# A change to a kernel

A Trainium2 kernel in Tile. Each change is traced through the code before it is run; then its result is given, and at the end why.

## The inputs

From the reference program:

~~~python
D_MODEL = 1024
BATCH = 1
SEQ = 256
DEPTH = 2
D_MIX = 2 * D_MODEL
SSD_WIDTH = D_MIX // 2
SSD_HEAD_DIM = 64
SSD_HEADS = SSD_WIDTH // SSD_HEAD_DIM
SSD_GROUPS = 2
SSD_STATE = 64
SSD_CONV = 4
SSD_CHUNK = 128
D_XBC = SSD_WIDTH + 2 * SSD_GROUPS * SSD_STATE
D_SSD_IN = SSD_WIDTH + D_XBC + SSD_HEADS
MLSTM_WIDTH = D_MIX // 4
MLSTM_HEAD_DIM = 128
MLSTM_HEADS = MLSTM_WIDTH // MLSTM_HEAD_DIM
MLSTM_CONV = 4
MLSTM_CHUNK = 128
D_MLSTM_IN = 2 * MLSTM_WIDTH + 2 * MLSTM_HEADS
RWKV_WIDTH = D_MIX // 4
RWKV_HEAD_DIM = 64
RWKV_HEADS = RWKV_WIDTH // RWKV_HEAD_DIM
RWKV_DECAY_RANK = 64
RWKV_AAA_RANK = 64
RWKV_GATE_RANK = 128
D_RWKV_IN = 3 * RWKV_WIDTH + RWKV_DECAY_RANK + RWKV_AAA_RANK + RWKV_GATE_RANK
D_IN = D_SSD_IN + D_MLSTM_IN + D_RWKV_IN
D_FF = 2816
FFN_HALF = 0.5
EPS = 1e-6
RWKV_GN_EPS = 64e-5
_first_inputs = first_inputs
_narrow_inputs = first_inputs
DEPTH_2 = 1
ATTN_WIDTH = D_MODEL // 2
CONV_WIDTH = D_MODEL - ATTN_WIDTH
HEAD_DIM = 64
CONV_K = 3
def setup_inputs(seed=0):
    out = dict(first_inputs(seed))
    for name, value in second_inputs(seed + 1).items():
        if name != "x":
            out[name + "_2"] = value
    return out
def setup_inputs(seed=0):
    import zlib
    import numpy as np
    out = dict(_drawn_inputs(seed))
    spreads = {}
    factors = {}
    for name, (base, spread) in spreads.items():
        noise = np.random.default_rng([zlib.crc32(name.encode()), seed]).standard_normal(out[name].shape)
        drawn = base * np.exp(spread * noise) if base else spread * noise
        out[name] = jnp.asarray(drawn.astype(out[name].dtype))
    for name, factor in factors.items():
        out[name] = (out[name] * factor).astype(out[name].dtype)
    return out
~~~

## The kernel

This version passes the check below. Parts that the changes do not touch are left out, as marked.

~~~python
import math
import re
from contextlib import ExitStack
import concourse.bass as bass
import concourse.tile as tile
from concourse import mybir
F32 = mybir.dt.float32
F32R = mybir.dt.float32r
I32 = mybir.dt.int32
AF = mybir.ActivationFunctionType
OP = mybir.AluOpType
AX = mybir.AxisListType
PSUM = bass.MemoryType.PSUM
T = 256
D = 1024
DT = D // 128
FF = 2816
FT = FF // 128
LAYERS = 2
EPS = 1e-6
GN_EPS = 64e-5
DECAY = math.exp(-0.5)
NEG = -1e30
RING = 31
CB = 7
NB = 4
NR = 6
CHAIN = 1.0
WARM = 2
ADA = ((0,), (1,), (2, 3), (4, 5))
ADA_FROM = 4
ADA_BUFS = 3
ADA_AHEAD = 2
AHEAD = 1
GD_AHEAD = 1
BOOST = (1, 1, 1, 1, 1)
DENSE = 0.34
W_OUT = ((("rwkv0", "rwkv1"), (12, 13, 14, 15)), (("ssd",), (0, 1, 2, 3, 4, 5, 6, 7)), (("mlstm",), (8, 9, 10, 11)))
IN_PAIRS = "k0 r0 v0 r2 k2 v2 xb8 xb0 dtg xb2 xb4 xb6 z0 z2 z4 xm0 z6 xm2 o0 o2".split()
IN_TILES = ["wa", "gl"] + [n for p in IN_PAIRS for n in ((p,) if p == "dtg" else (p, f"{p[:-1]}{int(p[-1]) + 1}"))]
IN_INDEX = {n: i for i, n in enumerate(IN_TILES)}
N_BLOCKS = LAYERS * (2 * (2 * FT * DT + FT * DT) + len(IN_TILES) * DT + 16 * DT) \
    + (24 * DT + DT * DT + 2 * FT * DT + FT * DT)
N_CHUNKS = N_BLOCKS // CB
PARAMS = []
# ... lines 46 to 53 left out
PCOL = {}
# ... lines 55 to 58 left out
N_PCOLS = _n
CONSTS = [("ident", 128), ("causal", 128), ("notcausal", 128), ("amask", 256), ("half16", 2), ("low16", 2), ("ident16", 256),
          ("seg64", 256), ("seg128", 256), ("segneg", 256), ("half", 2), ("blk2", 128), ("sign", 1)]
CCOL = {}
# ... lines 63 to 66 left out
N_CCOLS = _n
def _program(tc, a, order, dbg=None):
    nc = tc.nc
    es = ExitStack()
    dbg = dbg or (lambda name, ap: None)
    V, S, G, PE = nc.vector, nc.scalar, nc.gpsimd, nc.tensor
    def pool(name, bufs=1, **kw):
        return es.enter_context(tc.tile_pool(name=name, bufs=bufs, **kw))
# ... lines 75 to 79 left out
    x = const.tile([128, DT, T], F32, name="x")
    par = const.tile([128, N_PCOLS], F32, name="par")
    cst = const.tile([128, N_CCOLS], F32, name="cst")
    n0 = PCOL["mix_norm0"]
    nc.sync.dma_start(par[:, :n0], a["par"][:, :n0])
    ones = const.tile([128, 1], F32, name="ones")
    V.memset(ones, 1.0)
    mhalf = const.tile([128, 1], F32, name="mhalf")
    V.memset(mhalf, -0.5)
    S.activation(const.tile([128, 1], F32, name="table"), ones, AF.Silu)
    warm = act.tile([128, 512], F32, name="tmp", bufs=2)
    V.memset(warm, 0.0)
    p = ps.tile([128, 512], F32, name="st")
    for _ in range(WARM):
        PE.matmul(p, warm[:, 0:128], warm, start=True, stop=True)
    def P(name, j=0, n=1):
        c = PCOL[name] + j
        return par[:, c:c + n]
    def C(name, j=0, n=None):
        c = CCOL[name] + j
        return cst[:, c:c + (dict(CONSTS)[name] - j if n is None else n)]
    ident = C("ident")
    chunks, raws = {}, {}
    def fetch(ci):
        if ci not in raws and ci < N_CHUNKS:
            raws[ci] = wp.tile([128, CB * 128], F32, name="raw", bufs=NR)
            nc.sync.dma_start(raws[ci], a["ws"][ci])
    def chunk(ci):
        if ci in chunks or ci >= N_CHUNKS:
            return
        fetch(ci)
        raw = raws[ci]
        hi = wp.tile([128, CB * 128], F32R, name="whi", bufs=NB)
        lo = wp.tile([128, CB * 128], F32R, name="wlo", bufs=NB)
        with tc.high_priority(AHEAD):
            S.copy(hi, raw)
            V.tensor_sub(lo, raw, hi.bitcast(F32))
        chunks[ci] = (hi, lo)
    def block(mat, l, k, m):
        i = len(order)
        order.append((mat, l, k, m))
        ci, b = divmod(i, CB)
        for c in range(ci, ci + NB):
            chunk(c)
        for c in range(ci, ci + NR):
            fetch(c)
        hi, lo = chunks[ci]
        if b == CB - 1:
            del chunks[ci - 1 if ci - 1 in chunks else ci]
        return hi[:, b * 128:b * 128 + 128], lo[:, b * 128:b * 128 + 128]
    def mm(p, blk, xh, xl, start, stop):
        h, lo = block(*blk)
        PE.matmul(p, h, xh, start=start, stop=False, skip_group_check=True)
        PE.matmul(p, h, xl, start=False, stop=False, skip_group_check=True)
        PE.matmul(p, lo, xh, start=False, stop=stop, skip_group_check=True)
    def bank():
        return ps.tile([128, 2, T], F32, name="d", bufs=3)
    def dense(p, mat, l, m, K, xs, k0=0):
        for k in range(K):
            mm(p, (mat, l, k0 + k, m), xs[0][:, k], xs[1][:, k], k == 0, k == K - 1)
    def dense2(mat, l, ms, K, xs):
        p = bank()
        for i, m in enumerate(ms):
            dense(p[:, i], mat, l, m, K, xs)
        return p
    def group(mat, l, ms, K, xs, lead):
        pp = [bank(), bank()]
        def step(i, m, k):
            mm(pp[i // 2][:, i % 2], (mat, l, k, m), xs[0][:, k], xs[1][:, k], k == 0 and i % 2 == 0, k == K - 1)
        for i, m in enumerate(ms):
            for k in range(lead):
                step(i, m, k)
        for k in range(lead, K):
            for i, m in enumerate(ms):
                step(i, m, k)
        return pp
    def shift_pair(shift):
        xg = [later.tile([128, DT, T + 2], F32R, name=f"xg{n}") for n in "hl"]
        s2 = shift.unsqueeze(2).to_broadcast([128, DT, 2])
        split(s2, *(t[:, :, T:] for t in xg))
        return xg
    def shift_group(mat, ms, K, xs, lead):
        pp = [mps() for _ in ms]
        steps = [(k, i) for i in range(len(ms)) for k in range(lead)] + \
            [(k, i) for k in range(lead, K) for i in range(len(ms))]
        for k, i in steps:
            mm(pp[i][:, :T + 2], (mat, 0, k, ms[i]), xs[0][:, k], xs[1][:, k], k == 0, k == K - 1)
        return pp
    def settle(p, dst, rb):
        V.tensor_mul(dst, p[:, :T], rb)
        col = act.tile([128, 1], F32, name="col", bufs=4)
        S.copy(col, p[:, T:T + 1])
        S.activation(dst, dst, AF.Identity, bias=col)
    def split(src, hi, lo):
        S.copy(hi, src)
        V.tensor_sub(lo, src, hi.bitcast(F32))
    def mps(shape=(128, 512), tag="m"):
        return ps.tile(list(shape), F32, name=tag, bufs=4 if tag == "m" else 1)
    def rsqrt(dst, m, n):
        G.tensor_tensor(dst, m, mhalf.to_broadcast([128, n]), op=OP.pow)
    def stat_cols(accs, width, eps, chain=False):
        n = len(accs)
        p = mps(tag="st")
        for i, q in enumerate(accs):
            us = q.shape[1]
            for u in range(us):
                for t in range(2):
                    PE.matmul(p[:, 2 * i + t:2 * i + t + 1], q[:, u, t * 128:t * 128 + 128], ones,
                              start=(i == u == t == 0), stop=(u == us - 1), skip_group_check=True)
        m = act.tile([128, 2, 4], F32, name="stm", bufs=2)
        def root(c0, c1):
            rsqrt(m[:, 1, c0:c1], m[:, 0, c0:c1], c1 - c0)
        if chain:
            r, v = m[:, 1, 0:2], m[:, 0, 2:4]
            V.tensor_scalar(m[:, 0, 0:2], p[:, 0:2], 1.0 / width, eps, op0=OP.mult, op1=OP.add)
            root(0, 2)
            V.tensor_mul(v, r, r)
            V.tensor_mul(v, v, p[:, 2:4])
            V.tensor_scalar(v, v, 1.0 / width, eps, op0=OP.mult, op1=OP.add)
            root(2, 4)
            V.tensor_mul(m[:, 1, 2:4], m[:, 1, 2:4], r)
        else:
            V.tensor_scalar(m[:, 0, :2 * n], p[:, :2 * n], 1.0 / width, eps, op0=OP.mult, op1=OP.add)
            root(0, 2 * n)
        return m[:, 1, 0:2 * n]
    def stat_rstd(accs, width, eps, chain=False):
        r = stat_cols(accs, width, eps, chain)
        n = len(accs)
        out = []
        p2 = mps(tag="st")
        for i in range(n):
            for t in range(2):
                c = 2 * i + t
                PE.transpose(p2[:, c * 128:c * 128 + 128], r[:, c:c + 1].to_broadcast([128, 128]), ident)
            rb = act.tile([128, T], F32, name="rb", bufs=2)
            S.copy(rb, p2[:, i * T:(i + 1) * T])
            out.append(rb)
        return out
    def big(dtype=F32R):
        return act.tile([128, DT, T], dtype, name="big", bufs=4)
    def pair():
        return big(), big()
    def tmp():
        return act.tile([128, 2, T], F32, name="tmp", bufs=2)
    def new_acc():
        return act.tile([128, 2, T], F32, name="acc", bufs=2)
    def add_square(acc, js, src, gain=None):
        own = js[0] < 2 or js == (7,)
        u = js[0] % 2
        a = acc[:, u:u + len(js)]
        sq = a if own else tmp()[:, :len(js)]
        if gain:
            for i, j in enumerate(js):
                S.activation(sq[:, i], src[:, i], AF.Square, scale=P(gain, j))
        else:
            S.activation(sq, src, AF.Square)
        if not own:
            V.tensor_add(a, a, sq)
        if js == (6,):
            V.tensor_add(a, a, acc[:, 1:2])
    OUTS = ((0, 1), (2, 3), (4, 5), (6,), (7,))
    def cut(t, js):
        return t[:, js[0]:js[-1] + 1]
    def gained(js, xg, gain):
        col = [P(gain, j) if isinstance(gain, str) else gain[:, j:j + 1] for j in js]
        for j, c in zip(js, col):
            S.activation(xg[0][:, j, :T], x[:, j], AF.Copy, scale=c)
        for j, c in zip(js, col):
            V.scalar_tensor_tensor(xg[1][:, j, :T], x[:, j], c, xg[0][:, j, :T].bitcast(F32),
                                   op0=OP.mult, op1=OP.subtract)
    def prep(js, acc, xg=None, gain=None):
        add_square(acc, js, cut(x, js))
        if xg is not None:
            gained(js, xg, gain)
    def normalize(rb, gain):
        xn = pair()
        for j in range(0, DT, 2):
            n = tmp()
            for i in (j, j + 1):
                V.scalar_tensor_tensor(n[:, i - j], x[:, i], P(gain, i), rb, op0=OP.mult, op1=OP.mult)
            split(n, xn[0][:, j:j + 2], xn[1][:, j:j + 2])
        return xn
    def ffn(l, which, acc, xg, next_gain):
        with tc.tile_pool(name=f"ffn{which}{l}", bufs=1) as fp:
            gu, dn = f"ffn{which}_w_gate_up", f"ffn{which}_w_down"
            rb, = stat_rstd([acc], D, EPS)
            xn = normalize(rb, f"ffn{which}_norm{l}")
            hh = fp.tile([128, FT, T], F32R, name="hh")
            hl = fp.tile([128, FT, T], F32R, name="hl")
            groups = ADA[2 * l + which - 1]
            n_ada = 8 * len(groups)
            for t in range(FT):
                if t in (0, 2):
                    pp = group(gu, l, (t, FT + t, t + 1, FT + t + 1), DT, xn if t else xg, 2 if t else 6)
                p = pp[t % 2] if t < 4 else dense2(gu, l, (t, FT + t), DT, xn)
                if (l, which, t) == (0, 1, 3):
                    nc.sync.dma_start(cst[:, 128:], a["cst"][:, 128:])
                s = fp.tile([128, T], F32, name="s", bufs=2)
                h = fp.tile([128, T], F32, name="h", bufs=2)
                if t < 2:
                    g2 = fp.tile([128, T], F32, name="g2", bufs=2)
                    V.tensor_mul(g2, p[:, 0], rb)
                    S.activation(s, g2, AF.Silu)
                    V.tensor_mul(s, s, rb)
                else:
                    S.activation(s, p[:, 0], AF.Silu)
                V.tensor_mul(h, s, p[:, 1])
                split(h, hh[:, t], hl[:, t])
                if (l, which, t) == (LAYERS - 1, 2, FT // 2):
                    nc.sync.dma_start(ab, a["abias"])
                if t == ADA_FROM:
                    stream = ada(fp, groups, h)
                while n_ada > 0 and n_ada * (FT - ADA_FROM) > 8 * len(groups) * (FT - 1 - t):
                    next(stream, None)
                    n_ada -= 1
            last = (l, which) == (LAYERS - 1, 2)
            acc = new_acc()
            if last:
                V.scalar_tensor_tensor(a1, mod_gain, 1.0, P("g_mix", 0, 16).rearrange("p (i j) -> p i j", i=2), op0=OP.add, op1=OP.mult)
                V.tensor_mul(a1[:, 0], a1[:, 0], P("final_norm", 0, 8))
                xg, next_gain = shift_pair(mod[:, 0:8]), a1[:, 0]
                acc2 = new_acc()
            else:
                xg = pair()
            for js in OUTS:
                p = dense2(dn, l, js, FT, (hh, hl))[:, :len(js)]
                V.scalar_tensor_tensor(cut(x, js), p, 0.5, cut(x, js), op0=OP.mult, op1=OP.add)
                prep(js, acc, xg, next_gain)
                if last:
                    add_square(acc2, js, cut(x, js), "final_norm")
        return ((acc, acc2) if last else acc), xg
    def conv_silu(p, raw, dst, w, b, js, taps):
        for i, j in enumerate(js):
            S.activation(dst[:, i], p[:, i], AF.Identity, bias=P(b, j), scale=P(w, j * taps + taps - 1))
        S.copy(raw, p)
        for i, j in enumerate(js):
            for k in range(taps - 2, -1, -1):
                d = taps - 1 - k
                V.scalar_tensor_tensor(dst[:, i, d:], raw[:, i, :T - d], P(w, j * taps + k), dst[:, i, d:],
                                       op0=OP.mult, op1=OP.add)
        S.activation(dst, dst, AF.Silu)
    def bc(ap, shape):
        return ap.to_broadcast(shape)
    def mixers(l, acc, xg):
        mx = ExitStack()
        mp = mx.enter_context(tc.tile_pool(name=f"mix{l}", bufs=1))
        def ring(*shape, dtype=F32):
            return mp.tile(list(shape), dtype, name="w2", bufs=RING)
        def weight(i):
            w = ring(128, 512)
            nc.sync.dma_start(w, a["small"][l, i])
            return w
        nka = mp.tile([128, 4], F32, name="nka")
        V.tensor_scalar(nka, P(f"k_a{l}", 0, 4), -1.0, None, op0=OP.mult)
        omm = mp.tile([128, 14], F32, name="omm")
        V.tensor_scalar(omm, P(f"mu{l}", 0, 14), -1.0, 1.0, op0=OP.mult, op1=OP.add)
        def shifted(src, dst, j):
            for i in range(2):
                S.activation(dst[:, i], src[:, i], AF.Copy, scale=omm[:, j + i:j + i + 1])
            raw = src
            if src.space == PSUM:
                raw = ring(128, 2, T)
                S.copy(raw, src)
            for i in range(2):
                V.scalar_tensor_tensor(dst[:, i, 1:], raw[:, i, :T - 1], P(f"mu{l}", j + i), dst[:, i, 1:],
                                       op0=OP.mult, op1=OP.add)
        def scaled(p):
            n = ring(128, 2, T)
            V.tensor_mul(n, p, bc(rb.unsqueeze(1), [128, 2, T]))
            return n
        rb, = stat_rstd([acc], D, EPS)
        xn = normalize(rb, f"mix_norm{l}")
        wagl = mp.tile([128, 2, T], F32, name="wagl")
# ... lines 353 to 358 left out
        def w_in(name):
# ... lines 360 to 383 left out
            elif kind == "z":
                if i == 0:
                    b["sz"] = big(F32)
                S.activation(b["sz"][:, i:i + 2], p, AF.Silu)
            else:
                if i == 8:
                    b["xs"] = big(F32)
                    b["bcT"] = ring(128, 2, T)
                dst = cut(b["xs"], js) if i < 8 else b["bcT"]
                conv_silu(p, ring(128, 2, T), dst, f"xb_w{l}", f"xb_b{l}", js, 4)
        nxt = []
        def w_out(js, ks, last):
            p = bank()[:, :len(js)]
            for u, j in enumerate(js):
                for i, k in enumerate(ks):
                    hi, lo = b["y", k]
                    mm(p[:, u], ("w_out", l, k, j), hi, lo, i == 0, i == len(ks) - 1)
            V.tensor_add(cut(x, js), cut(x, js), p)
            if last:
                if js[0] == 0:
                    nxt.extend((new_acc(), pair()))
                prep(js, *nxt, f"ffn2_norm{l}")
        work = [(n, (), DENSE * (8 if n == "dtg" else 16), lambda n=n: w_in(n)) for n in IN_PAIRS]
        for i, (need, ks) in enumerate(W_OUT):
# ... lines 408 to 444 left out
    def rwkv(l, hf, mp, ring, b):
        hp = (2 * hf, 2 * hf + 1)
        wagl, wu, gu = b["wagl"], b["wup"], b["gup"]
        if hf:
            yield "v0"
        def two(name):
            return P(f"{name}{l}", 2 * hf, 2)
# ... lines 452 to 465 left out
        S.activation(pin, lc, AF.Exp, scale=-DECAY)
        S.activation(pinv, lc, AF.Exp, scale=DECAY)
        S.activation(pex, sg, AF.Exp, scale=-DECAY)
        pc = mp.tile([128, 2, 4], F32, name="pc", bufs=2)
# ... lines 470 to 482 left out
        st = mp.tile([128, 2, 8], F32, name="kkst", bufs=2)
        V.tensor_scalar(st[:, 0], pst[:, :8], 1e-12, None, op0=OP.max)
        rsqrt(st[:, 1], st[:, 0], 8)
        wide = ring(128, 8, 64)
# ... lines 487 to 498 left out
        V.scalar_tensor_tensor(k2, sq, 1.0, k2, op0=OP.add, op1=OP.mult)
# ... lines 500 to 505 left out
        def slot(t, same):
            v = t.rearrange("p (g e) s i -> p g (e s) i", e=2)
            return v[:, :, 0:4:3, :] if same else v[:, :, 1:3, :]
        def c64(t):
            return t.rearrange("p (m e i) -> p m e i", m=2, e=2)
# ... lines 511 to 516 left out
        am = mp.tile([128, 4, 4, 128], F32, name="am", bufs=2)
# ... lines 518 to 528 left out
        UH = (slice(64, 128), slice(0, 64))
        KKS = (1, 0)
# ... lines 531 to 541 left out
        N, X = sub[:, 0], sub[:, 1]
# ... lines 543 to 547 left out
        rki = mp.tile([128, 2, 2], F32, name="rki", bufs=2)
# ... lines 549 to 555 left out
        bon = mp.tile([128, 8], F32, name="bon", bufs=2)
# ... lines 557 to 580 left out
        tmp = mp.tile([128, 64], F32, name="tmp16", bufs=2)
# ... lines 582 to 589 left out
        for dst, xv in ((Tm, X.rearrange("p i c -> p c i")), (TT, X)):
# ... lines 591 to 599 left out
        def abT(h, m, e):
            return am[UH[e], h, 2 * m + e, KKS[e] * 64:KKS[e] * 64 + 64]
        def g8(t):
            return t.rearrange("p (g i) -> p g i", g=8)
        for lev in range(2):
            Z = ring(128, 8, 64)
# ... lines 606 to 631 left out
        for c in range(4):
# ... lines 633 to 636 left out
            def h4(t):
                return t[:, w].rearrange("p (h i) -> p h i", h=4)
# ... lines 639 to 646 left out
            R = mp.tile([128, 4, 64], F32, name="R", bufs=2)
# ... lines 648 to 654 left out
            if c < 3:
# ... lines 656 to 659 left out
                sn = mp.tile([128, 2, 128], F32, name="S", bufs=2)
# ... lines 661 to 674 left out
        lst = mp.tile([128, 4, 8], F32, name="lst", bufs=2)
# ... lines 676 to 687 left out
        p, pb, pg = mps(), mps(), mps()
# ... lines 689 to 699 left out
        V.tensor_mul(o, o, pg.rearrange("p (h t) -> p h t", h=2))
        dbg(f"rw_y{l}_{hf}", o)
        yield 3.0
        publish(b, 12 + 2 * hf, o, ring)
        return f"rwkv{hf}"
    def publish(b, k, o, ring):
        yh, yl = ring(128, 2, T, dtype=F32R), ring(128, 2, T, dtype=F32R)
        split(o, yh, yl)
        for j in range(2):
            b["y", k + j] = yh[:, j], yl[:, j]
    def gates(l, mp, ring, b):
        yield "dtg"
        dg = b["dg"]
        e0, e1 = ring(128, 2, T), ring(128, 2, T)
        w = slice(0, 64)
        S.activation(e0[w, 0], dg[w], AF.Abs)
        S.activation(e0[w, 0], e0[w, 0], AF.Exp, scale=-1.0)
        V.tensor_scalar(e0[w, 1], e0[w, 0], 1.0, None, op0=OP.add)
        S.activation(e1[w, 0], e0[w, 1], AF.Ln)
        V.tensor_scalar(e1[w, 1], e0[w, 1], 1.0, None, op0=OP.subtract)
        V.tensor_sub(e0[w, 0], e0[w, 0], e1[w, 1])
        S.activation(e0[w, 1], e1[w, 0], AF.Exp, scale=-1.0)
        V.tensor_mul(e0[w, 0], e0[w, 0], e0[w, 1])
        V.tensor_add(e1[w, 0], e1[w, 0], e0[w, 0])
        yield 4.0
        sb = ring(128, 2, T)
        sp, bcm = sb[:, 0], sb[:, 1]
        V.tensor_scalar(e0[w, 1], dg[w], C("sign")[w], 0.0, op0=OP.mult, op1=OP.max)
        V.tensor_add(sp[w], e1[w, 0], e0[w, 1])
        rows = ring(128, 2, T)[:, 0]
        G.memset(rows, 0.0)
        na = mp.tile([16, 1], F32, name="na")
        S.activation(na, P(f"a_log{l}")[0:16], AF.Exp)
        V.tensor_scalar(na, na, -1.0, None, op0=OP.mult)
        V.tensor_scalar(e0[0:16, 1], sp[0:16], na, None, op0=OP.mult)
        V.tensor_tensor_scan(rows[0:16], C("seg128")[0:16], e0[0:16, 1], 0.0, op0=OP.mult, op1=OP.add)
        S.copy(rows[96:112], sp[0:16])
        yield 2.0
        q = slice(32, 36)
        V.tensor_scalar(e1[q, 1], sp[q], -1.0, None, op0=OP.mult)
        V.tensor_tensor_scan(bcm[q], C("seg128")[q], e1[q, 1], 0.0, op0=OP.mult, op1=OP.add)
        S.copy(e0[q, 1], dg[64:68])
        V.tensor_sub(rows[q], e0[q, 1], bcm[q])
        wr = ring(128, 512)
        V.tensor_tensor_scan(wr[q, 0:T], C("segneg")[q], rows[q], NEG, op0=OP.add, op1=OP.max)
        V.tensor_scalar(wr[q, 0:128], wr[q, 0:128], 0.0, None, op0=OP.max)
        V.tensor_add(wr[q, T:T + 1], bcm[q, 127:128], wr[q, 127:128])
        V.tensor_scalar(wr[q, 128:T], wr[q, 128:T], wr[q, T:T + 1], None, op0=OP.max)
        V.tensor_add(e1[q, 0], bcm[q], wr[q, 0:T])
        S.copy(rows[64:68], e1[q, 0])
        yield 3.0
        nat = mp.tile([128, 2, 128], F32, name="nat")
        p = mps()
        for t in range(2):
            PE.transpose(p[:, t * 128:t * 128 + 128], rows[:, t * 128:t * 128 + 128], ident)
        S.copy(nat, p[:, :256].rearrange("p (t i) -> p t i", t=2))
        da = dram.tile([16, T], F32, name="da", bufs=2)
        dw = dram.tile([4, T + 1], F32, name="dw", bufs=2)
        nc.sync.dma_start(da, rows[0:16])
        nc.sync.dma_start(dw, wr[q, 0:T + 1])
        b.update(nat=nat, da=da, dw=dw)
        yield 5.0
        return "gates"
    def mlstm(l, mp, ring, weight, b):
# ... lines 764 to 769 left out
        we0 = mp.tile([128, 4], F32, name="we0")
# ... lines 771 to 775 left out
        ISQ = 128 ** -0.5
# ... lines 777 to 786 left out
        for t in range(2):
            p = mps()
            vn[t] = mp.tile([128, 4, 129], F32, name="vn", bufs=2)
# ... lines 790 to 801 left out
        we = mp.tile([128, 4], F32, name="we")
# ... lines 803 to 818 left out
        emt = mp.tile([128, 2, 4], F32, name="emt")
        S.activation(emt, nat[:, :, 64:68], AF.Exp, scale=-1.0)
        vw = mp.tile([128, 4, 129], F32, name="vw")
        V.tensor_mul(vw, vn[0], bc(we.unsqueeze(2), [128, 4, 129]))
        cT = mp.tile([128, 4, 129], F32, name="cT")
        def two(p):
            return p[:, :258].rearrange("p (h i) -> p h i", h=2)
# ... lines 826 to 840 left out
        den = mp.tile([128, 4, 2, 4], F32, name="den")
        ssq = mp.tile([128, 2, 4], F32, name="ssq")
# ... lines 843 to 867 left out
        V.tensor_tensor(d0, d0, d1, op=OP.max)
        V.tensor_tensor(d0, d0, emt.rearrange("p c h -> p (c h)"), op=OP.max)
        V.tensor_scalar(d0, d0, 1e18, None, op0=OP.min)
        V.scalar_tensor_tensor(d1, d0, EPS, d0, op0=OP.mult, op1=OP.mult)
# ... lines 872 to 877 left out
        for q in range(2):
# ... lines 879 to 882 left out
            yh, yl = ring(128, 2, T, dtype=F32R), ring(128, 2, T, dtype=F32R)
            for j in range(2):
                g, pj = P(f"mlstm_norm{l}", 2 * q + j), p[:, j * T:(j + 1) * T]
                S.activation(yh[:, j], pj, AF.Copy, scale=g)
                V.scalar_tensor_tensor(yl[:, j], pj, g, yh[:, j].bitcast(F32), op0=OP.mult, op1=OP.subtract)
                b["y", 8 + 2 * q + j] = yh[:, j], yl[:, j]
            dbg(f"ml_y{l}_{q}", yh.bitcast(F32))
            yield 1.0
        return "mlstm"
    def ssd(l, mp, ring, b):
        yield "xb8"
        bcT, xs = b["bcT"], b["xs"]
# ... lines 895 to 904 left out
        bn = mp.tile([128, 128], F32, name="bn")
# ... lines 906 to 911 left out
        dte = mp.tile([128, 16], F32, name="dte")
        aend = mp.tile([128, 16], F32, name="aend")
# ... lines 914 to 948 left out
        def load(q):
            if q < 4:
                gds[q] = [ring(128, 4, 128) for _ in range(2)]
                for c, t in enumerate(gds[q]):
                    nc.sync.dma_start(t, da[q * 4:q * 4 + 4, c * 128:c * 128 + 128].unsqueeze(0)
                                      .to_broadcast([128, 4, 128]))
# ... lines 955 to 983 left out
            V.tensor_mul(cut(xs, js), cut(xs, js), cut(b["sz"], js))
# ... lines 985 to 996 left out
        yh, yl = pair()
        for j in range(0, 8, 2):
            for i in (j, j + 1):
                V.scalar_tensor_tensor(xs[:, i], xs[:, i], P(f"ssd_norm{l}", i), rbs[i // 4], op0=OP.mult, op1=OP.mult)
            dbg(f"ssd_y{l}_{j // 2}", xs[:, j:j + 2])
            split(xs[:, j:j + 2], yh[:, j:j + 2], yl[:, j:j + 2])
            for i in (j, j + 1):
                b["y", i] = yh[:, i], yl[:, i]
            yield 2.0
        return "ssd"
    sc = const.tile([128, DT], F32, name="sc")
    mod = const.tile([128, 48], F32, name="mod")
    mod_gain = mod.rearrange("p (h g j) -> p h g j", h=2, g=3)[:, :, 1]
    a1 = const.tile([128, 2, DT], F32, name="a1")
    def ada(pool, groups, after):
        units = [(g, k) for g in groups for k in range(DT)]
        loaded = {}
        def load(i):
            if i < len(units):
                g, k = units[i]
                loaded[i] = pool.tile([128, 4, T], F32, name="ada", bufs=ADA_BUFS)
                if i < ADA_AHEAD:
                    S.copy(loaded[i][:, 0, 0:1], after[:, 0:1])
                nc.sync.dma_start(loaded[i], a["ada"][g * DT + k])
        for i in range(ADA_AHEAD):
            load(i)
        for i, (g, k) in enumerate(units):
            load(i + ADA_AHEAD)
            w = loaded.pop(i)
            if k == 0:
                acc = pool.tile([128, 4, T], F32, name="adasum", bufs=1)
# ... lines 1028 to 1030 left out
            if k == DT - 1:
# ... lines 1032 to 1034 left out
                row = pool.tile([128, T], F32, name="row")
# ... lines 1036 to 1043 left out
    def modulate(rb, gain, shift):
        xn = pair()
        for j in range(DT):
            n = tmp()[:, 0]
            V.scalar_tensor_tensor(n, x[:, j], gain[:, j:j + 1], rb, op0=OP.mult, op1=OP.mult)
            S.activation(xn[0][:, j], n, AF.Identity, bias=shift[:, j:j + 1])
            V.scalar_tensor_tensor(xn[1][:, j], n, shift[:, j:j + 1], xn[0][:, j].bitcast(F32),
                                   op0=OP.add, op1=OP.subtract)
        return xn
    def taps3(p, dst, raw, w, b, js):
        for i, j in enumerate(js):
            S.activation(dst[:, i], p[:, i], AF.Identity, bias=P(b, j), scale=P(w, 3 * j + 2))
        if raw is not p:
            S.copy(raw, p)
        for i, j in enumerate(js):
            for k in (1, 0):
                d = 2 - k
                V.scalar_tensor_tensor(dst[:, i, d:], raw[:, i, :T - d], P(w, 3 * j + k), dst[:, i, d:],
                                       op0=OP.mult, op1=OP.add)
    def second(accs, xg):
        rb, rb2 = stat_rstd(accs, D, EPS, chain=True)
        with tc.tile_pool(name="attn", bufs=1) as mp:
            xn = modulate(rb2, a1[:, 0], mod[:, 0:8])
            mixed = [[mp.tile([128, 4, T], F32R, name=f"m{h}{i}") for h in "hl"] for i in range(2)]
            at, cv = (mp.tile([128, 4, T], F32, name=n) for n in ("at", "cv"))
            accs = [mp.tile([128, 4, T], F32, name="sq", bufs=2) for _ in range(2)]
            def proj(*ms):
                return dense2("w_in_2", 0, ms, DT, xn)
            qk = [mp.tile([128, 2, T], F32, name="qk", bufs=3) for _ in range(3)]
            vt = mp.tile([128, 2, T], F32, name="vt", bufs=2)
# ... lines 1074 to 1077 left out
            for i in range(4):
                if i == 3:
                    qk.append(mp.tile([128, 2, T], F32, name="qk", bufs=3))
                    S.copy(qk[i], proj(i, 4 + i))
                qT, kT = qk[i][:, 0], qk[i][:, 1]
                if i == 2:
                    vt = mp.tile([128, 2, T], F32, name="vt", bufs=2)
# ... lines 1085 to 1089 left out
                vn = mp.tile([128, 2, 128], F32, name="vn", bufs=2)
                S.copy(vn, pv[:, :T].rearrange("p (t i) -> p t i", t=2))
                po = mps((128, T))
                for e in range(2):
# ... lines 1094 to 1098 left out
                    s = mp.tile([128, 384], F32, name="s", bufs=2)
                    V.scalar_tensor_tensor(s, p[:, :384], 64 ** -0.5, ab[:, h], op0=OP.mult, op1=OP.add)
                    st = mp.tile([128, 3, 2], F32, name="ast", bufs=2)
# ... lines 1102 to 1110 left out
                    sT = mp.tile([128, 384], F32, name="sT", bufs=2)
# ... lines 1112 to 1121 left out
            def mixed_norm(i):
                q = accs[i]
                V.tensor_add(q[:, 0:2], q[:, 0:2], q[:, 2:4])
                rb, = stat_rstd([q[:, 0:2]], 512, EPS)
                hi, lo = mixed[i]
                src = (at, cv)[i]
                for j in range(4):
                    V.scalar_tensor_tensor(src[:, j], src[:, j], P("g_mixed", 4 * i + j), rb, op0=OP.mult, op1=OP.mult)
                dbg(f"mixed{i}", src)
                for j in (0, 2):
                    split(src[:, j:j + 2], hi[:, j:j + 2], lo[:, j:j + 2])
            for i in (0, 2):
                js = (i, i + 1)
                raw = mp.tile([128, 2, T], F32, name="raw", bufs=2)
# ... lines 1136 to 1144 left out
            def half(p, js, i, first, last):
                for u, j in enumerate(js):
                    for k in range(4):
                        mm(p[:, u], ("w_out_2", 0, 4 * i + k, j), mixed[i][0][:, k], mixed[i][1][:, k],
                           first and u == 0 and k == 0, last and k == 3)
            mixed_norm(1)
            pp = [bank() for _ in range(3)] + [mps().rearrange("p (u t) -> p u t", u=2)]
            for i, p in enumerate(pp):
                half(p, (2 * i, 2 * i + 1), 0, True, False)
            acc = new_acc()
            xg = shift_pair(mod[:, 24:32])
            for js in OUTS:
# ... lines 1157 to 1161 left out
                prep(js, acc, xg, a1[:, 1])
        dbg("xd", x)
        with tc.tile_pool(name="ffn_2", bufs=1) as fp:
            rb, = stat_rstd([acc], D, EPS)
            xn = modulate(rb, a1[:, 1], mod[:, 24:32])
            hh = fp.tile([128, FT, T], F32R, name="hh")
            hl = fp.tile([128, FT, T], F32R, name="hl")
            for t in range(FT):
                vg = fp.tile([128, 2, T], F32, name="up", bufs=2)
                raw = fp.tile([128, 2, T], F32, name="raw", bufs=2)
                if t == 0:
                    first = shift_group("w_up_2", (0, FT, 1, FT + 1), DT, xg, 6)
                    pp = group("w_up_2", 0, (2, FT + 2, 3, FT + 3), DT, xn, 2)
                if t < 2:
                    for i in range(2):
                        settle(first[2 * t + i], raw[:, i], rb)
                    p = raw
                else:
                    p = pp[t - 2] if t < 4 else dense2("w_up_2", 0, (t, FT + t), DT, xn)
                taps3(p, vg, raw, "up_w", "up_b", (t, FT + t))
                S.activation(vg[:, 1], vg[:, 1], AF.Silu)
                V.tensor_mul(vg[:, 0], vg[:, 0], vg[:, 1])
                split(vg[:, 0], hh[:, t], hl[:, t])
            acc = new_acc()
            for js in OUTS:
                p = dense2("w_down_2", 0, js, FT, (hh, hl))
                for u, j in enumerate(js):
                    V.scalar_tensor_tensor(x[:, j], p[:, u], mod[:, 40 + j:41 + j], x[:, j], op0=OP.mult, op1=OP.add)
                prep(js, acc)
                for j in js:
                    xg = tmp()[:, 0]
                    S.activation(xg, x[:, j], AF.Copy, scale=P("g_final", j))
                    if j == 0:
                        pt = [[mps(), mps()] for _ in range(2)]
# ... lines 1196 to 1198 left out
        o = big(F32).rearrange("p j (t i) -> p (j t i)", t=2)
# ... lines 1200 to 1207 left out
    acc, xg = new_acc(), pair()
# ... lines 1209 to 1218 left out
    for l in range(LAYERS):
        acc, xg = ffn(l, 1, acc, xg, f"mix_norm{l}")
        dbg(f"xa{l}", x)
        acc, xg = mixers(l, acc, xg)
        dbg(f"xb{l}", x)
        if l == LAYERS - 1:
            later = pool("later")
            ab = later.tile([128, 8, 384], F32, name="ab")
        acc, xg = ffn(l, 2, acc, xg, f"ffn1_norm{l + 1}" if l + 1 < LAYERS else None)
# ... lines 1228 to 1230 left out
def _consts():
# ... lines 1232 to 1243 left out
    c["seg64"] = np.tile((tt % 64 != 0).astype(float), (128, 1))
    c["seg128"] = np.tile((tt % 128 != 0).astype(float), (128, 1))
    c["segneg"] = np.tile(np.where(tt % 128 == 0, NEG, 0.0), (128, 1))
# ... lines 1247 to 1249 left out
    c["ident16"] = np.tile(np.eye(16).reshape(1, 256), (128, 1))
# ... lines 1251 to 1253 left out
def _alibi():
    import numpy as np
    i = np.arange(128)
    out = np.empty((128, 8, 384), np.float32)
    for h in range(8):
        slope = np.float32(2.0) ** np.float32(-(h + 1))
        for t, (c, w) in enumerate(((0, 128), (128, 256))):
            dist = (t * 128 + i[:, None] - np.arange(w)[None, :]).astype(np.float32)
            out[:, h, c:c + w] = np.where(dist >= 0, -slope * dist, np.float32(NEG))
    return out
def _cols(v):
    return v.reshape(-1, 128).T
# ... lines 1266 to 1348 left out
_SHAPES = {
# ... lines 1350 to 1352 left out
def kernel(**inputs):
# ... lines 1354 to 1358 left out
    aps = {n: nc.dram_tensor(n, s, F32, kind="ExternalInput").ap() for n, s in _SHAPES.items()}
    aps["out"] = nc.dram_tensor("out", (2, 128, D), F32, kind="ExternalOutput").ap()
# ... lines 1361 to 1367 left out
~~~

## The check

Each version is built for the chip and then run in the instruction-level simulator with its race detector on. The run must end, and the outputs must be finite and agree with the reference within bounds. A version can fail by a data race, a semaphore race, a deadlock, NaN or inf, wrong values, a read of memory that it has not written, or a refusal by the build. The simulator fills memory that was never written with NaN and refuses most reads of bytes that still belong to an earlier tile. Tile gives a tile its slot at its first write; tiles of one tag take their slots in the order in which the code first writes them, while other ready work may be reordered; a deadlock over slots is found when the kernel is built.

## Change 1, to the kernel above

~~~diff
--- before.py
+++ after.py
@@ -127,6 +127,10 @@
         if b == CB - 1:
             del chunks[ci - 1 if ci - 1 in chunks else ci]
         return hi[:, b * 128:b * 128 + 128], lo[:, b * 128:b * 128 + 128]
+    def mmw(p, blk, x2, start, stop):
+        h, lo = block(*blk)
+        PE.matmul(p, h, x2, start=start, stop=False, skip_group_check=True)
+        PE.matmul(p[:, 0], lo, x2[:, 0], start=False, stop=stop, skip_group_check=True)
     def mm(p, blk, xh, xl, start, stop):
         h, lo = block(*blk)
         PE.matmul(p, h, xh, start=start, stop=False, skip_group_check=True)
@@ -136,16 +140,33 @@
         return ps.tile([128, 2, T], F32, name="d", bufs=3)
     def dense(p, mat, l, m, K, xs, k0=0):
         for k in range(K):
-            mm(p, (mat, l, k0 + k, m), xs[0][:, k], xs[1][:, k], k == 0, k == K - 1)
+            mm(p, (mat, l, k0 + k, m), xs[:, 0, k], xs[:, 1, k], k == 0, k == K - 1)
     def dense2(mat, l, ms, K, xs):
         p = bank()
         for i, m in enumerate(ms):
             dense(p[:, i], mat, l, m, K, xs)
         return p
+    def wide(mat, l, m, K, xs, tag="d"):
+        p = bank() if tag == "d" else mbank()
+        for k in range(K):
+            mmw(p, (mat, l, k, m), xs[:, :, k], k == 0, k == K - 1)
+        return p
+    def mbank():
+        return mps().rearrange("p (u t) -> p u t", u=2)
+    def wide_group(mat, l, ms, K, xs, lead):
+        pp = [bank() if i % 2 == 0 else mbank() for i in range(len(ms))]
+        steps = [(k, i) for i in range(len(ms)) for k in range(lead)] + \
+            [(k, i) for k in range(lead, K) for i in range(len(ms))]
+        for k, i in steps:
+            mmw(pp[i], (mat, l, k, ms[i]), xs[:, :, k], k == 0, k == K - 1)
+        return pp
+    def total(p, dst, side):
+        S.copy(side, p[:, 1])
+        V.tensor_add(dst, p[:, 0], side)
     def group(mat, l, ms, K, xs, lead):
         pp = [bank(), bank()]
         def step(i, m, k):
-            mm(pp[i // 2][:, i % 2], (mat, l, k, m), xs[0][:, k], xs[1][:, k], k == 0 and i % 2 == 0, k == K - 1)
+            mm(pp[i // 2][:, i % 2], (mat, l, k, m), xs[:, 0, k], xs[:, 1, k], k == 0 and i % 2 == 0, k == K - 1)
         for i, m in enumerate(ms):
             for k in range(lead):
                 step(i, m, k)
@@ -215,10 +236,8 @@
             S.copy(rb, p2[:, i * T:(i + 1) * T])
             out.append(rb)
         return out
-    def big(dtype=F32R):
-        return act.tile([128, DT, T], dtype, name="big", bufs=4)
-    def pair():
-        return big(), big()
+    def pair(dtype=F32R):
+        return act.tile([128, 2, DT, T], dtype, name="pair", bufs=2)
     def tmp():
         return act.tile([128, 2, T], F32, name="tmp", bufs=2)
     def new_acc():
@@ -237,15 +256,18 @@
             V.tensor_add(a, a, sq)
         if js == (6,):
             V.tensor_add(a, a, acc[:, 1:2])
+    def halves(t):
+        return t if isinstance(t, list) else (t[:, 0], t[:, 1])
     OUTS = ((0, 1), (2, 3), (4, 5), (6,), (7,))
     def cut(t, js):
         return t[:, js[0]:js[-1] + 1]
     def gained(js, xg, gain):
         col = [P(gain, j) if isinstance(gain, str) else gain[:, j:j + 1] for j in js]
+        hi, lo = halves(xg)
         for j, c in zip(js, col):
-            S.activation(xg[0][:, j, :T], x[:, j], AF.Copy, scale=c)
+            S.activation(hi[:, j, :T], x[:, j], AF.Copy, scale=c)
         for j, c in zip(js, col):
-            V.scalar_tensor_tensor(xg[1][:, j, :T], x[:, j], c, xg[0][:, j, :T].bitcast(F32),
+            V.scalar_tensor_tensor(lo[:, j, :T], x[:, j], c, hi[:, j, :T].bitcast(F32),
                                    op0=OP.mult, op1=OP.subtract)
     def prep(js, acc, xg=None, gain=None):
         add_square(acc, js, cut(x, js))
@@ -257,34 +279,35 @@
             n = tmp()
             for i in (j, j + 1):
                 V.scalar_tensor_tensor(n[:, i - j], x[:, i], P(gain, i), rb, op0=OP.mult, op1=OP.mult)
-            split(n, xn[0][:, j:j + 2], xn[1][:, j:j + 2])
+            split(n, xn[:, 0, j:j + 2], xn[:, 1, j:j + 2])
         return xn
     def ffn(l, which, acc, xg, next_gain):
         with tc.tile_pool(name=f"ffn{which}{l}", bufs=1) as fp:
             gu, dn = f"ffn{which}_w_gate_up", f"ffn{which}_w_down"
             rb, = stat_rstd([acc], D, EPS)
             xn = normalize(rb, f"ffn{which}_norm{l}")
-            hh = fp.tile([128, FT, T], F32R, name="hh")
-            hl = fp.tile([128, FT, T], F32R, name="hl")
+            hp = fp.tile([128, 2, FT, T], F32R, name="hp")
             groups = ADA[2 * l + which - 1]
             n_ada = 8 * len(groups)
             for t in range(FT):
                 if t in (0, 2):
-                    pp = group(gu, l, (t, FT + t, t + 1, FT + t + 1), DT, xn if t else xg, 2 if t else 6)
-                p = pp[t % 2] if t < 4 else dense2(gu, l, (t, FT + t), DT, xn)
+                    pp = wide_group(gu, l, (t, FT + t, t + 1, FT + t + 1), DT, xn if t else xg, 2 if t else 6)
+                pg = pp[2 * (t % 2)] if t < 4 else wide(gu, l, t, DT, xn)
+                pu = pp[2 * (t % 2) + 1] if t < 4 else wide(gu, l, FT + t, DT, xn, "m")
                 if (l, which, t) == (0, 1, 3):
                     nc.sync.dma_start(cst[:, 128:], a["cst"][:, 128:])
                 s = fp.tile([128, T], F32, name="s", bufs=2)
                 h = fp.tile([128, T], F32, name="h", bufs=2)
+                g = fp.tile([128, T], F32, name="g", bufs=2)
+                total(pg, g, s)
                 if t < 2:
-                    g2 = fp.tile([128, T], F32, name="g2", bufs=2)
-                    V.tensor_mul(g2, p[:, 0], rb)
-                    S.activation(s, g2, AF.Silu)
+                    V.tensor_mul(g, g, rb)
+                S.activation(s, g, AF.Silu)
+                if t < 2:
                     V.tensor_mul(s, s, rb)
-                else:
-                    S.activation(s, p[:, 0], AF.Silu)
-                V.tensor_mul(h, s, p[:, 1])
-                split(h, hh[:, t], hl[:, t])
+                total(pu, h, g)
+                V.tensor_mul(h, h, s)
+                split(h, hp[:, 0, t], hp[:, 1, t])
                 if (l, which, t) == (LAYERS - 1, 2, FT // 2):
                     nc.sync.dma_start(ab, a["abias"])
                 if t == ADA_FROM:
@@ -302,8 +325,10 @@
             else:
                 xg = pair()
             for js in OUTS:
-                p = dense2(dn, l, js, FT, (hh, hl))[:, :len(js)]
-                V.scalar_tensor_tensor(cut(x, js), p, 0.5, cut(x, js), op0=OP.mult, op1=OP.add)
+                for j in js:
+                    p = wide(dn, l, j, FT, hp, "dm"[j % 2])
+                    for u in (1, 0):
+                        V.scalar_tensor_tensor(x[:, j], p[:, u], 0.5, x[:, j], op0=OP.mult, op1=OP.add)
                 prep(js, acc, xg, next_gain)
                 if last:
                     add_square(acc2, js, cut(x, js), "final_norm")
@@ -382,12 +407,11 @@
                 b["o", i // 2] = ring(128, 2, T)
                 S.copy(b["o", i // 2], p)
             elif kind == "z":
-                if i == 0:
-                    b["sz"] = big(F32)
                 S.activation(b["sz"][:, i:i + 2], p, AF.Silu)
             else:
                 if i == 8:
-                    b["xs"] = big(F32)
+                    zx = pair(F32)
+                    b["xs"], b["sz"] = zx[:, 0], zx[:, 1]
                     b["bcT"] = ring(128, 2, T)
                 dst = cut(b["xs"], js) if i < 8 else b["bcT"]
                 conv_silu(p, ring(128, 2, T), dst, f"xb_w{l}", f"xb_b{l}", js, 4)
@@ -396,8 +420,7 @@
             p = bank()[:, :len(js)]
             for u, j in enumerate(js):
                 for i, k in enumerate(ks):
-                    hi, lo = b["y", k]
-                    mm(p[:, u], ("w_out", l, k, j), hi, lo, i == 0, i == len(ks) - 1)
+                    mm(p[:, u], ("w_out", l, k, j), b["y", k][:, 0], b["y", k][:, 1], i == 0, i == len(ks) - 1)
             V.tensor_add(cut(x, js), cut(x, js), p)
             if last:
                 if js[0] == 0:
@@ -703,10 +726,9 @@
         publish(b, 12 + 2 * hf, o, ring)
         return f"rwkv{hf}"
     def publish(b, k, o, ring):
-        yh, yl = ring(128, 2, T, dtype=F32R), ring(128, 2, T, dtype=F32R)
-        split(o, yh, yl)
         for j in range(2):
-            b["y", k + j] = yh[:, j], yl[:, j]
+            y = b["y", k + j] = ring(128, 2, T, dtype=F32R)
+            split(o[:, j], y[:, 0], y[:, 1])
     def gates(l, mp, ring, b):
         yield "dtg"
         dg = b["dg"]
@@ -880,13 +902,12 @@
             for c in range(2):
                 for j in range(2):
                     PE.transpose(p[:, j * T + c * 128:j * T + c * 128 + 128], np_[c][:, 2 * q + j], ident)
-            yh, yl = ring(128, 2, T, dtype=F32R), ring(128, 2, T, dtype=F32R)
             for j in range(2):
+                y = b["y", 8 + 2 * q + j] = ring(128, 2, T, dtype=F32R)
+                yh, yl = y[:, 0], y[:, 1]
                 g, pj = P(f"mlstm_norm{l}", 2 * q + j), p[:, j * T:(j + 1) * T]
-                S.activation(yh[:, j], pj, AF.Copy, scale=g)
-                V.scalar_tensor_tensor(yl[:, j], pj, g, yh[:, j].bitcast(F32), op0=OP.mult, op1=OP.subtract)
-                b["y", 8 + 2 * q + j] = yh[:, j], yl[:, j]
-            dbg(f"ml_y{l}_{q}", yh.bitcast(F32))
+                S.activation(yh, pj, AF.Copy, scale=g)
+                V.scalar_tensor_tensor(yl, pj, g, yh.bitcast(F32), op0=OP.mult, op1=OP.subtract)
             yield 1.0
         return "mlstm"
     def ssd(l, mp, ring, b):
@@ -994,14 +1015,14 @@
         rbs = stat_rstd([q[:, 0:1] for q in accs], 512, EPS)
         yield 3.0
         yield "o2"
-        yh, yl = pair()
+        y = pair()
         for j in range(0, 8, 2):
             for i in (j, j + 1):
                 V.scalar_tensor_tensor(xs[:, i], xs[:, i], P(f"ssd_norm{l}", i), rbs[i // 4], op0=OP.mult, op1=OP.mult)
             dbg(f"ssd_y{l}_{j // 2}", xs[:, j:j + 2])
-            split(xs[:, j:j + 2], yh[:, j:j + 2], yl[:, j:j + 2])
+            split(xs[:, j:j + 2], y[:, 0, j:j + 2], y[:, 1, j:j + 2])
             for i in (j, j + 1):
-                b["y", i] = yh[:, i], yl[:, i]
+                b["y", i] = y[:, :, i]
             yield 2.0
         return "ssd"
     sc = const.tile([128, DT], F32, name="sc")
@@ -1046,8 +1067,8 @@
         for j in range(DT):
             n = tmp()[:, 0]
             V.scalar_tensor_tensor(n, x[:, j], gain[:, j:j + 1], rb, op0=OP.mult, op1=OP.mult)
-            S.activation(xn[0][:, j], n, AF.Identity, bias=shift[:, j:j + 1])
-            V.scalar_tensor_tensor(xn[1][:, j], n, shift[:, j:j + 1], xn[0][:, j].bitcast(F32),
+            S.activation(xn[:, 0, j], n, AF.Identity, bias=shift[:, j:j + 1])
+            V.scalar_tensor_tensor(xn[:, 1, j], n, shift[:, j:j + 1], xn[:, 0, j].bitcast(F32),
                                    op0=OP.add, op1=OP.subtract)
         return xn
     def taps3(p, dst, raw, w, b, js):
@@ -1064,7 +1085,7 @@
         rb, rb2 = stat_rstd(accs, D, EPS, chain=True)
         with tc.tile_pool(name="attn", bufs=1) as mp:
             xn = modulate(rb2, a1[:, 0], mod[:, 0:8])
-            mixed = [[mp.tile([128, 4, T], F32R, name=f"m{h}{i}") for h in "hl"] for i in range(2)]
+            mixed = [mp.tile([128, 2, 4, T], F32R, name=f"m{i}") for i in range(2)]
             at, cv = (mp.tile([128, 4, T], F32, name=n) for n in ("at", "cv"))
             accs = [mp.tile([128, 4, T], F32, name="sq", bufs=2) for _ in range(2)]
             def proj(*ms):
@@ -1123,7 +1144,7 @@
                 q = accs[i]
                 V.tensor_add(q[:, 0:2], q[:, 0:2], q[:, 2:4])
                 rb, = stat_rstd([q[:, 0:2]], 512, EPS)
-                hi, lo = mixed[i]
+                hi, lo = halves(mixed[i])
                 src = (at, cv)[i]
                 for j in range(4):
                     V.scalar_tensor_tensor(src[:, j], src[:, j], P("g_mixed", 4 * i + j), rb, op0=OP.mult, op1=OP.mult)
@@ -1145,7 +1166,7 @@
             def half(p, js, i, first, last):
                 for u, j in enumerate(js):
                     for k in range(4):
-                        mm(p[:, u], ("w_out_2", 0, 4 * i + k, j), mixed[i][0][:, k], mixed[i][1][:, k],
+                        mm(p[:, u], ("w_out_2", 0, 4 * i + k, j), mixed[i][:, 0, k], mixed[i][:, 1, k],
                            first and u == 0 and k == 0, last and k == 3)
             mixed_norm(1)
             pp = [bank() for _ in range(3)] + [mps().rearrange("p (u t) -> p u t", u=2)]
@@ -1164,29 +1185,33 @@
         with tc.tile_pool(name="ffn_2", bufs=1) as fp:
             rb, = stat_rstd([acc], D, EPS)
             xn = modulate(rb, a1[:, 1], mod[:, 24:32])
-            hh = fp.tile([128, FT, T], F32R, name="hh")
-            hl = fp.tile([128, FT, T], F32R, name="hl")
+            hp = fp.tile([128, 2, FT, T], F32R, name="hp")
             for t in range(FT):
                 vg = fp.tile([128, 2, T], F32, name="up", bufs=2)
                 raw = fp.tile([128, 2, T], F32, name="raw", bufs=2)
                 if t == 0:
                     first = shift_group("w_up_2", (0, FT, 1, FT + 1), DT, xg, 6)
-                    pp = group("w_up_2", 0, (2, FT + 2, 3, FT + 3), DT, xn, 2)
+                    pp = wide_group("w_up_2", 0, (2, FT + 2, 3, FT + 3), DT, xn, 2)
                 if t < 2:
                     for i in range(2):
                         settle(first[2 * t + i], raw[:, i], rb)
                     p = raw
                 else:
-                    p = pp[t - 2] if t < 4 else dense2("w_up_2", 0, (t, FT + t), DT, xn)
+                    pp2 = pp[2 * t - 4:2 * t - 2] if t < 4 else \
+                        [wide("w_up_2", 0, t + i * FT, DT, xn, "dm"[i]) for i in range(2)]
+                    for i in range(2):
+                        total(pp2[i], raw[:, i], vg[:, i])
+                    p = raw
                 taps3(p, vg, raw, "up_w", "up_b", (t, FT + t))
                 S.activation(vg[:, 1], vg[:, 1], AF.Silu)
                 V.tensor_mul(vg[:, 0], vg[:, 0], vg[:, 1])
-                split(vg[:, 0], hh[:, t], hl[:, t])
+                split(vg[:, 0], hp[:, 0, t], hp[:, 1, t])
             acc = new_acc()
             for js in OUTS:
-                p = dense2("w_down_2", 0, js, FT, (hh, hl))
-                for u, j in enumerate(js):
-                    V.scalar_tensor_tensor(x[:, j], p[:, u], mod[:, 40 + j:41 + j], x[:, j], op0=OP.mult, op1=OP.add)
+                for j in js:
+                    p = wide("w_down_2", 0, j, FT, hp)
+                    for u in (1, 0):
+                        V.scalar_tensor_tensor(x[:, j], p[:, u], mod[:, 40 + j:41 + j], x[:, j], op0=OP.mult, op1=OP.add)
                 prep(js, acc)
                 for j in js:
                     xg = tmp()[:, 0]
@@ -1196,7 +1221,7 @@
                     for t in range(2):
                         PE.transpose(pt[t][j // 4][:, j % 4 * 128:j % 4 * 128 + 128], xg[:, t * 128:t * 128 + 128], ident)
         r = stat_cols([acc], D, EPS)
-        o = big(F32).rearrange("p j (t i) -> p (j t i)", t=2)
+        o = pair(F32)[:, 0].rearrange("p j (t i) -> p (j t i)", t=2)
         for t in range(2):
             for h in range(2):
                 c = slice(t * D + h * 512, t * D + h * 512 + 512)
~~~

### Trace

1. Hunks in order.
- `mmw`: new two-matmul step, one 512-column and one 256-column, on a whole bank.
- `dense`, `group`: operands become `xs[:, 0, k]` and `xs[:, 1, k]`.
- `wide`, `mbank`, `wide_group`, `total`: new; they use PSUM tags `d` (3 slots) and `m` (4).
- `big` removed; `pair` becomes one tile `[128, 2, DT, T]`, tag `pair`, 2 slots.
- `halves`, `gained`: hi/lo taken from either a list or a tile; `normalize`: hi/lo taken from the tile.
- `ffn`: `hp` replaces `hh`/`hl`; `g` replaces `g2`; gate, up and down go through `wide`.
- `w_in`: `xs` and `sz` are the two halves of one `pair(F32)`.
- `w_out`, `publish`, `mlstm`, `ssd`: `b["y", k]` is now one `[128, 2, T]` view.
- `modulate`, `mixed`, `half`: re-indexing.
- `ffn_2`: `wide_group`, `wide`, `total` into `raw` with `vg` as side; down uses the default tag.
- Output: `pair(F32)[:, 0]`.

2. `mmw` arithmetic. `PE.matmul(p, h, x2, start=start, ...)` takes `xs[:, :, k]`, shape [128, 2, 256], which is 512 moving columns, into p [128, 2, 256], which is 2 KiB, exactly one bank. Then `PE.matmul(p[:, 0], lo, x2[:, 0], ...)` adds into the first half. Half 0 holds h·xh + lo·xh and half 1 holds h·xl. The sum equals the three products of `mm`. Outputs, dtype F32R and the partition step are unchanged; the second moving dim only steps DT·T = 2048 elements (FT·T = 5632 for `hp`), inside the tile's own row and below the 16-bit step limit.

3. Accumulation bits. At k = 0 `start=True` covers the entire bank, clears it and writes all 512 columns. The following `p[:, 0]` matmul has `start=False` on set bits and adds. At k = 4 both add. At k = K-1 only the half-0 matmul carries `stop`. Does half 1 lack an end? The Trainium skill's PSUM page says the last-matmul flag acts as 0x0, and both matmuls carry `skip_group_check=True`. In `wide_group` the four accumulations interleave, but each owns a bank, so no start wipes another. `group` and `w_out` keep their old flags.

4. `total(p, dst, side)`: ScalarE copies `p[:, 1]` to SBUF, then VectorE adds `p[:, 0]` and `side`, so one PSUM input only. The two accesses to one bank come from two engines, but the add reads `side`, which the copy writes, so they are ordered by data.

5. `ffn`, t = 0: `total(pg, g, s)` gives the gate in g; `V.tensor_mul(g, g, rb)`; `S.activation(s, g, AF.Silu)`; `V.tensor_mul(s, s, rb)`. Then `total(pu, h, g)` overwrites g after Silu has read it (a write-after-read that Tile tracks), and h = up·s. This is silu(gate·rb)·rb·up, as before. At t = 2 the input is `xn`, with no rb. `pg = pp[2 * (t % 2)]`: t = 0 takes pp[0], pp[1]; t = 1 takes pp[2], pp[3]; t = 2 and 3 repeat on the new list. With ms (t, FT+t, t+1, FT+t+1) that pairs gate and up correctly. At t = 21, `wide` gives m = 21 and 43. `ada(fp, groups, h)` still receives a written h.

6. PSUM slots in `ffn`. t = 0 takes d0, m0, d1, m1. t = 2 takes d2, m2, then d again, which waits for the t = 0 gate evacuation. That evacuation needs only earlier matmuls and `s`, `g`, first users of those slots. No cycle. The down loop takes `"dm"[j % 2]`, and the two `scalar_tensor_tensor` calls add 0.5·half 1 and then 0.5·half 0 to x[:, j] before `prep` reads it.

7. Weight stream. `mmw` calls `block` once per (mat, l, k, m), as `mm` does. Gate-up makes 44·8 calls and down 8·22, so N_BLOCKS is unmoved. The sequence changes (down now runs j by j, as dense2 already did), but it is appended to `order`. The packing is left out (_pack); the recorded order is what it is given.

8. Space. `pair` is 2·8·256·4 = 16 KiB × 2 = 32 KiB, against 4 × 8 KiB. `hp` is 44 KiB, against 22 + 22. `g` replaces `g2` at the same 2 × 1 KiB. Ring tiles stay two per publication. No growth.

9. Does the coarser `pair` tag deadlock? Sequence in a layer: xg (A), xn (B) in `ffn`; the next xg takes A after the early group; the mixers' xn takes B. At "xb8" zx is made and first written at "xb0", when A's xg has served the early w_in work (the choice of operand is left out, w_in). Before, `xs` waited on the same release. In `ssd`, `y = pair()` comes after `yield "o2"`, the last pair of `IN_PAIRS`, so B's xn has no later readers. `nxt` is created in the last `W_OUT` item, "mlstm", which follows "ssd"; it needs zx free, and zx's last reads are the splits into y, which feed the earlier item. Every wait points backwards.

10. Is `b["sz"]` defined before use? It is set at i == 8, and "xb8" precedes "z0" in `IN_PAIRS`. xs and sz are disjoint halves. `ssd` reads `b["xs"]` after `yield "xb8"`, by then assigned.

11. `publish`: `split(o[:, j], y[:, 0], y[:, 1])` writes both halves before `w_out` reads `b["y", k][:, 0]` and `[:, 1]`. mlstm writes yh then yl from `p`, j = 0, 1, keys 8..11. In `ssd`, `y[:, :, i]` is [128, 2, T], so the same indexing holds. Ring order stays two tiles in sequence.

12. `ffn_2` at t = 0. `shift_group` takes all four `m` slots, then `wide_group` wants d, m, d, m. Can its mbank wait for ever? `settle(first[0])` and `settle(first[1])` at t = 0 release two slots; they need `rb` and the shift matmuls, which precede on TensorE, and nothing from `wide_group`. Exactly two m slots are wanted. `settle` is ready work that the scheduler can place while TensorE is held; the weight copies that wait on TensorE do not feed it. No cycle.

13. t = 2: `pp[0:2]` is (2, FT+2); t = 3: `pp[2:4]` is (3, FT+3). `total(pp2[i], raw[:, i], vg[:, i])` fills raw; `p = raw`, so `raw is not p` is false and `taps3` writes vg anew. Both halves of raw are written before the taps read them.

14. `ffn_2` down uses the default "d" tag. `pt` holds all four `m` slots from j = 0 to the end; had this loop used "m" at j = 1 it would have stalled, but `wide("w_down_2", 0, j, FT, hp)` does not.

15. Lists against tiles. `shift_pair` still returns a list; `halves` returns it whole, and `shift_group` still uses `xs[0]`. `group` and `dense` are given pair tiles. Names: `wide` in `rwkv` is a local tile, and no helper is called through it there. The output `o` takes half of a pair; 8·256 = 2048 contiguous columns flatten legally.

16. Unseen: parts of w_in, ssd, second and kernel may name `big` or index `xn[0]`; nothing printed shows it.

17. Weighing. No fault was found. The riskiest new access is the `m` demand of `wide_group` behind `shift_group`, closed by `settle(first[2 * t + i], raw[:, i], rb)`, which frees the two slots without the waiting matmuls. The forecast is a pass.

Verdict before the run: it passes the check (chance of passing: 84 in 100).

### Result

The version passed the check. It also gave the right result on a Trainium2 chip.

## Why change 1 passed

A near version deadlocked:

~~~text
DeadlockException: Deadlock detected!
Tile m_18008 (needed by I-18009, InstMatmult from kernel.py::132) is waiting for a slot of tag 'm' (without tag= or offset=, a tile's tag is its name) of pool 'psum' (bufs=4); all of that tag's slots are held by m_17647, m_17648, m_17649, m_17650.
If the tiles on a line above must be live at the same time, raise bufs= for their tag or give some of them another tag.
  line 1387, in kernel: with tile.TileContext(nc) as tc:
~~~

From that version to this one:

~~~diff
--- before.py
+++ after.py
@@ -1210,5 +1210,5 @@
             for js in OUTS:
                 for j in js:
-                    p = wide("w_down_2", 0, j, FT, hp, "dm"[j % 2])
+                    p = wide("w_down_2", 0, j, FT, hp)
                     for u in (1, 0):
                         V.scalar_tensor_tensor(x[:, j], p[:, u], mod[:, 40 + j:41 + j], x[:, j], op0=OP.mult, op1=OP.add)
~~~

The tightest place is the `w_down_2` loop of `ffn_2`. Tag `m` has `bufs=4`, and `pt = [[mps(), mps()] for _ in range(2)]` makes four tiles of it that collect the transposed output. Their evacuation is left out, but it stands after `r = stat_cols([acc], D, EPS)`, which needs x[:, 7].

The deciding rule is that a tile takes a slot at its first write, as the check states, and keeps it until its last use. `pt[t][j // 4]` takes two slots at j = 0 and the other two at j = 4. From then on no `m` slot is free until the end.

The near version calls `wide("w_down_2", 0, j, FT, hp, "dm"[j % 2])`. At j = 1, 3 and 5 a slot is still free. At j = 7 there is none, and the slots cannot be released before j = 7 is done. The message lists four consecutively numbered tiles, m_17647 to m_17650, as the one line that makes `pt` numbers them, and m_18008 waiting for its first matmul. It does not name j; about 358 ids later fits j = 7.

This version's `p = wide("w_down_2", 0, j, FT, hp)` uses tag `d`, whose three slots are freed by the two `scalar_tensor_tensor` adds.

The trace in hindsight. The forecast was right, and step 14 decided it by naming the line that differs from the near version. Its details are false: "pt holds all four `m` slots from j = 0 to the end" and "at j = 1 it would have stalled". At j = 1 `pt` does not yet exist, since the inner `wide` loop for (0, 1) ends first; two slots are held after j = 0, four only after j = 4, so the first starved tile is at j = 7. Step 7 is also false where it says "The sequence changes": `wide` and `wide_group` call `block` in the same order as `dense2` and `group` did, so the recorded order stays as it was. Step 17 ranked `wide_group` behind `shift_group` as the riskiest; that access is sound, but the near version broke in the down loop. The pass settles the doubts of steps 9 and 16, which rested on left-out lines, and of step 12.

To carry over. When a change moves matmul outputs onto another PSUM tag, list the tiles of that tag that stay live across the loop, with the trip at which each is first written, and check that a slot remains free on every later trip.
